# A change to a kernel

A Trainium2 kernel in raw Bass. Each change is traced through the code before it is run; then its result is given, and at the end why.

## The inputs

From the reference program:

~~~python
D_MODEL = 1024
BATCH = 1
SEQ = 256
DEPTH = 2
DEC_BATCH = 1
DEC_SEQ = 32
PAST_LEN = 256
CHUNK = 64
D_RNN = D_MODEL
RNN_BLOCKS = 16
RNN_BW = D_RNN // RNN_BLOCKS
CONV_W = 4
RG_C = 8.0
HEAD_DIM = 64
N_Q_HEADS = D_MODEL // HEAD_DIM
N_KV_HEADS = 2
GQA = N_Q_HEADS // N_KV_HEADS
WINDOW = 128
WIN_CHUNKS = WINDOW // CHUNK
ROPE_THETA = 10000.0
N_EXPERTS = 64
TOP_K = 8
N_GROUPS = 8
TOPK_GROUPS = 4
D_EXPERT = 256
D_SHARED = 256
ROUTED_SCALE = 2.5
MOE_BLOCK = 128
DN_ALPHA = (2 * DEPTH) ** 0.25
DN_BETA = (8 * DEPTH) ** -0.25
LN_EPS = 1e-5
Q_OFF = D_RNN
K_OFF = Q_OFF + N_Q_HEADS * HEAD_DIM
V_OFF = K_OFF + N_KV_HEADS * HEAD_DIM
GR_OFF = V_OFF + N_KV_HEADS * HEAD_DIM
GA_OFF = GR_OFF + D_MODEL
IN_COLS = GA_OFF + D_MODEL
kernel_name = 'hawk_swa_moe_streaming_step'
~~~

The reference program's inputs, by name, type and shape:

~~~text
x_prompt: float32 [1, 256, 1024]
x_sample: float32 [1, 32, 1024]
cache_k: float32 [2, 1, 128, 2, 64]
cache_v: float32 [2, 1, 128, 2, 64]
state_h: float32 [2, 1, 1024]
state_conv: float32 [2, 1, 3, 1024]
w_in: float32 [2, 1024, 4352]
conv_w: float32 [2, 4, 1024]
conv_b: float32 [2, 1024]
w_a: float32 [2, 16, 64, 64]
b_a: float32 [2, 1024]
w_x: float32 [2, 16, 64, 64]
b_x: float32 [2, 1024]
a_param: float32 [2, 1024]
sinks: float32 [2, 16]
w_br_rnn: float32 [2, 1024, 1024]
w_br_attn: float32 [2, 1024, 1024]
w_out: float32 [2, 1024, 1024]
ln1_g: float32 [2, 1024]
ln1_b: float32 [2, 1024]
w_router: float32 [2, 1024, 64]
e_bias: float32 [2, 64]
w1: float32 [2, 64, 1024, 256]
w3: float32 [2, 64, 1024, 256]
w2: float32 [2, 64, 256, 1024]
ws1: float32 [2, 1024, 256]
ws3: float32 [2, 1024, 256]
ws2: float32 [2, 256, 1024]
ln2_g: float32 [2, 1024]
ln2_b: float32 [2, 1024]
~~~

## The kernel

This version passes the check below. Parts that the changes do not touch are left out, as marked.

~~~python
from contextlib import ExitStack
import concourse.bass as bass
from concourse import mybir
F32 = mybir.dt.float32
F32R = mybir.dt.float32r
I32 = mybir.dt.int32
ALU = mybir.AluOpType
ACT = mybir.ActivationFunctionType
AX_X = mybir.AxisListType.X
P = 128
D = 1024
KC = D // P
TP, TS = 256, 32
T = TP + TS
TOK = [(0, 128), (128, 128), (256, 32)]
NT = len(TOK)
HD = 64
NQ = D // HD
NKV = 2
CONV_W = 4
RG_C = 8.0
NE, TOPK, NG, TOPG = 64, 8, 8, 4
EPG = NE // NG
DE = 256
ME = DE // P
ROUTED_SCALE = 2.5
SCALE = HD ** -0.5
WIN = 128
PAST = 256
CHUNK = 64
LN_EPS = 1e-5
Q_OFF, K_OFF = D, 2 * D
V_OFF = K_OFF + NKV * HD
GR_OFF = V_OFF + NKV * HD
GA_OFF = GR_OFF + D
CAP = 64
QUAD = 4
NQUAD = NE // QUAD
MAX_ROUNDS = -(-T // CAP)
XC = (CONV_W - 1) + TP + (CONV_W - 1) + TS
US = TP + (CONV_W - 1)
U = US + TS
V_CW, V_CB, V_BA, V_BX, V_AP, V_G1, V_B1, V_G2, V_B2, V_H0, V_CS = 0, 4, 5, 6, 7, 8, 9, 10, 11, 12, 13
NV = 16
CONSTS = dict(ident=P, upper=P, ones=P, mask=3 * P, cos=T, sin=T, iota=QUAD * CAP, pads=4, thr=MAX_ROUNDS - 1, valid=NT, blank=NT)
# ... lines 46 to 49 left out
NCONST = _n
BIG = 1.0e30
MARK = -3.0e38
Z_RNN, Z_Q, Z_K, Z_V, Z_LRU, Z_GATE, Z_OUT, Z_FILL1, Z_SH2, Z_FILL2, Z_N = 0, 8, 16, 17, 18, 34, 50, 58, 66, 74, 82
Z_HALF = Z_N // 2
Z_FIRST = KC // 2
PIECES = ([("in", 256 * j) for j in range(4)] + [("q", j) for j in range(4)] + [("in", K_OFF)]
# ... lines 57 to 59 left out
ND = len(PIECES)
D_IN, D_Q, D_KV, D_G, D_BR, D_OUT, D_ROUTER = 0, 4, 8, 9, 17, 25, 29
RING = 3
SPLIT = [d for d in range(ND) if d != D_KV and d < D_ROUTER]
DMAS = {"q": 4, "br_attn": 2}
SLOT_INC = [sum(16 * DMAS.get(PIECES[d][0], 1) for d in range(s, ND, RING)) for s in range(RING)]
VECTOR_DMAS, CACHED_DMAS = 11, 6
EXPERTS_AFTER = (D_G, D_G + 2, D_G + 4, D_ROUTER + 2, D_ROUTER + 2, D_ROUTER + 2)
GATES_AHEAD = ((0, 1), (2, 3), (4,))
GATES_WITH = ((5, 6), (7,), (8,), (9, 10), (11,), (12, 13), (14,), (15,))
H_WITH = 2
CH = 133
FREE = 1
def piece_landed(L, d):
    return L * SLOT_INC[d % RING] + sum(16 * DMAS.get(PIECES[x][0], 1) for x in range(d % RING, d + 1, RING))
def z_count(L, i):
    return Z_FIRST + L * Z_HALF + i // 2
def build(nc, inp, out, depth, alpha):
    with ExitStack() as ctx:
        def sb(name, shape, dt=F32, scope=ctx):
            return scope.enter_context(nc.sbuf_tensor(name, shape, dt))
        def sem(name):
            return ctx.enter_context(nc.semaphore(name))
        def low_place(name, shape):
            with ExitStack() as scope:
                return sb(name, shape, F32R, scope)
        ps = ctx.enter_context(nc.psum_tensor("ps", [P, 8, 512], F32))
        cst = sb("cst", [P, NCONST])
        C = {k: cst[:, C_AT[k]:C_AT[k] + w] for k, w in CONSTS.items()}
        ident = C["ident"]
# ... lines 90 to 110 left out
        gate = sb("gate", [P, NT, NE])
        rank = sb("rank", [P, NT, NE])
# ... lines 113 to 124 left out
        S = sb("S", [P, 2, 2, 3 * P], scope=s1)
# ... lines 126 to 144 left out
        s2 = ExitStack()
        xh = sb("xh", [P, NT, D], F32R, scope=s2)
# ... lines 147 to 150 left out
        xg = sb("xg", [P, KC, QUAD * CAP], scope=s2)
        oh = sb("oh", [P, NT, QUAD * CAP], F32R, scope=s2)
        ohT = sb("ohT", [P, 2, T], F32R, scope=s2)
        sil = sb("sil", [P, DE], scope=s2)
        hid = sb("hid", [P, DE], scope=s2)
        hidT = sb("hidT", [P, ME, 2 * CAP], scope=s2)
        s2b = ExitStack()
# ... lines 158 to 166 left out
        score = sb("score", [P, NT, NE], scope=s2b)
# ... lines 168 to 170 left out
        s2b.close()
        yh = sb("yh", [P, 2, D], F32R, scope=s2)
        yl = sb("yl", [P, 2, D], F32R, scope=s2)
        iota = sb("iota_w", [P, QUAD * CAP], scope=s2)
        gsl = sb("gsl", [P, 2], scope=s2)
        ffT = sb("ffT", [P, KC, T], scope=s2)
        s2.close()
# ... lines 178 to 228 left out
        kv_stored = sem("kv_stored")
# ... lines 230 to 255 left out
        score_clear = sem("score_clear")
# ... lines 257 to 262 left out
        sh_silu = sem("sh_silu")
        sh_hid = sem("sh_hid")
        oh_ready = sem("oh_ready")
        xg_full = sem("xg_full")
        xg_kept = sem("xg_kept")
        w13_done = sem("w13_done")
        silu_done = sem("silu_done")
        hid_ready = sem("hid_ready")
        w2_done = sem("w2_done")
        hid_turned = sem("hid_turned")
# ... lines 273 to 275 left out
        ohT_full = sem("ohT_full")
        ohT_ready = sem("ohT_ready")
        c_full = sem("c_full")
        c_added = sem("c_added")
        next_round = sem("next_round")
        wait_carried = {e.engine: sem(f"wait_carried{i}") for i, e in enumerate((nc.sync, nc.gpsimd, nc.tensor, nc.scalar, nc.vector))}
        block = ctx.enter_context(nc.Block())
        def wait_piece_used(eng, L, d):
# ... lines 284 to 304 left out
        def carry_wait(eng):
            eng.sem_inc(wait_carried[eng.engine], 1)
# ... lines 307 to 342 left out
            def load_w13(L, i, es):
                for e in es:
                    at = L * NE + i * QUAD + e
                    for j, w in enumerate(("w1", "w3")):
                        src = inp[w].rearrange("l e (p k) c -> (l e) p (k c)", k=KC)[bass.ds(at, 1)]
                        sp.dma_start(experts[:, e, j, :], src.rearrange("o p x -> p (o x)")).then_inc(w13_in[e], 16)
            def load_w2(L, i, u):
                for e in (2 * u, 2 * u + 1):
                    at = L * NE + i * QUAD + e
                    src = inp["w2"].rearrange("l e (m p) c -> (l e) p m c", p=P)[bass.ds(at, 1)]
                    dst = experts[:, e, 2, :].rearrange("p (m c) -> p m c", m=ME)
                    sp.dma_start(dst, src.rearrange("o p m c -> p (o m) c")).then_inc(w2_in[e], 16)
# ... lines 355 to 388 left out
                def low_parts(f0, f1):
                    for f in range(f0, f1):
                        slot, low = dense[:, SPLIT[f] % RING, :], dense_lo[:, SPLIT[f] % RING, :]
                        for h in range(2):
                            x = slice(h * KC * P, (h + 1) * KC * P)
                            pool.wait_ge(whi_ready, (L * len(SPLIT) + f) * 2 + (h + 1))
                            nc.gpsimd.tensor_tensor(low[:, x], slot[:, x], as_f(whi[:, f % 2, x]), ALU.subtract)\
                                .then_inc(wlo_ready, 1)
# ... lines 397 to 435 left out
        def _(pe):
            mm, transpose = nc.tensor.matmul, nc.tensor.transpose
            def bank_of(L, i):
                pe.wait_ge(z_free[i % 2], z_count(L, i))
                return ps[:, i % 2, :]
            def over_features(bank, d, col, rhs, n):
                w = dense[:, d % RING, :].rearrange("p (k c) -> p k c", k=KC)
                for k in range(KC):
                    last = mm(bank[:, 0:n], w[:, k, col:col + P], rhs(k), start=k == 0, stop=k == KC - 1)
                return last
            def over_parts(L, bank, d, col, hi, lo, ready=None):
                f = SPLIT.index(d)
                w_hi = whi[:, f % 2, :].rearrange("p (k c) -> p k c", k=KC)
                w_lo = dense_lo[:, d % RING, :].rearrange("p (k c) -> p k c", k=KC)
                for k in range(KC):
                    if col == 0 and k % 4 == 0:
                        pe.wait_ge(wlo_ready, (L * len(SPLIT) + f) * 2 + (k // 4 + 1))
                    if ready:
                        ready(k)
# ... lines 455 to 458 left out
            def piece(L, d):
                pe.wait_ge(dense_in[d % RING], piece_landed(L, d))
            def fill_xT(wait):
                for c in range(KC):
                    wait(c)
                    for t, (at, n) in enumerate(TOK):
                        last = transpose(ps[:, c % 2, at:at + n], tok[0:n, t, c * P:c * P + P], ident[0:n, 0:n])
                    last.then_inc(z_ready[c % 2], 1)
            def to_tokens(src):
                for t, (at, n) in enumerate(TOK):
                    for h in range(2):
                        for c in range(4):
                            last = transpose(ps[0:n, 2 + 2 * t + h, c * P:c * P + P], src[:, 4 * h + c, at:at + n], ident)
                        last.then_inc(tok_ps, 1)
            for s in (w13_done, w2_done, c_full, ohT_full, hid_turned):
                pe.sem_inc(s, FREE)
            pe.wait_ge(ident_in, 16)
            pe.wait_ge(x_in, 32)
            fill_xT(lambda c: pe.wait_ge(z_free[c % 2], c // 2) if c >= 2 else None)
            pe.wait_ge(vectors_in, VECTOR_DMAS * 16)
            pe.wait_ge(cached_in, CACHED_DMAS * 16)
# ... lines 480 to 487 left out
            with pe.Fori(0, depth) as L:
# ... lines 489 to 491 left out
                for m in range(KC):
                    ready = (lambda k: pe.wait_ge(x_lo_ready, L * KC + k + 1)) if m == 0 else None
                    over_parts(L, bank_of(L, Z_RNN + m), D_IN + m // 2, m % 2 * P, x_hi, x_lo, ready).then_inc(z_ready[m % 2], 1)
                for c in range(KC):
# ... lines 496 to 505 left out
                for c in range(KC):
                    pe.wait_ge(u_ready, L * KC + c + 1)
                    for j in range(2):
                        bank = bank_of(L, Z_LRU + 2 * c + j)
                        mm(bank[:, 0:U], wax[:, j, c, :], u_[:, c, :], start=True, stop=True).then_inc(z_ready[j], 1)
                def gate_chunks(ms):
                    for m in ms:
                        over_parts(L, bank_of(L, Z_GATE + m), D_G + m // 2, m % 2 * P, x_hi, x_lo).then_inc(z_ready[m % 2], 1)
                def pair_scores(c):
                    if c == 0:
                        pe.wait_ge(s_exp, L * (KC + 1) + 1)
                    else:
                        pe.wait_ge(s_masked, L * KC + c)
                    for h in range(2):
                        lo, hi = h * HD, h * HD + HD
                        mm(ps[:, 2 + h, 0:TP], qT[lo:hi, c, P:TP], kT[lo:hi, 0:TP], start=True, stop=True)
                        last = mm(ps[:, 2 + h, TP:TP + P], qT[lo:hi, c, 0:P], kT[lo:hi, 0:P], start=True, stop=True)
                    last.then_inc(s_scores, 1)
# ... lines 524 to 557 left out
                def pair_output(c):
                    n = L * (KC + 1) + c + 1
                    pe.wait_ge(s_pT_kept, n + 1)
                    pe.wait_ge(o_ready, n)
                    for h in range(2):
                        lo, hi = h * HD, h * HD + HD
                        pt = PTa[:, c % 2, h, :]
                        mm(ps[lo:hi, 6, P:2 * P], v[:, 0, lo:hi], pt[:, 0:P], start=True, stop=False)
                        mm(ps[lo:hi, 6, P:2 * P], v[:, 1, lo:hi], pt[:, P:2 * P], start=False, stop=True)
                        last = mm(ps[lo:hi, 6, 0:P], v[:, 0, lo:hi], pt[:, 2 * P:3 * P], start=True, stop=True)
                    last.then_inc(s_o, 1)
# ... lines 569 to 616 left out
                def shared_up(j):
                    piece(L, D_ROUTER + 1 + j)
                    for m in range(ME):
                        last = over_features(ps[:, 4 + 2 * j + m, :], D_ROUTER + 1 + j, m * P, xk, T)
                    last.then_inc(sh_ready, 1)
# ... lines 622 to 632 left out
                def shared_down():
                    d = D_ROUTER + 3
                    piece(L, d)
                    pe.wait_ge(sh_hid, (L + 1) * 2)
                    w = dense[:, d % RING, :].rearrange("p (m c) -> p m c", m=ME)
                    for c in range(KC):
                        bank = bank_of(L, Z_SH2 + c)
                        for m in range(ME):
                            last = mm(bank[:, 0:T], w[:, m, c * P:c * P + P], hs[:, m, :], start=m == 0, stop=m == ME - 1)
                        last.then_inc(z_ready[c % 2], 1)
                    for b in range(2):
                        pe.wait_ge(z_free[b], z_count(L, Z_SH2 + KC))
                def gather(n, js=range(4)):
                    pe.wait_ge(oh_ready, n + 1)
                    for j in js:
                        if j >= 2:
                            pe.wait_ge(xg_kept, n * 4 + (j - 1))
                        for k in (2 * j, 2 * j + 1):
                            o = ps[:, j % 2, k % 2 * 256:k % 2 * 256 + 256]
                            x = slice(k * P, k * P + P)
                            if k == 0:
                                pe.wait_ge(xh_ready, (L + 1) * NT)
                                pe.wait_ge(xl_ready, (L + 1) * NT)
                            for t in range(NT - 1):
                                mm(o, xh[:, t, x], oh[:, t, :], start=t == 0, stop=False)
                                mm(o, xl[:, t, x], oh[:, t, :], start=False, stop=False)
                            last = mm(o, xh[0:2 * TS, NT - 1, x], oh[0:2 * TS, NT - 1, :], start=False, stop=True)
                        last.then_inc(xg_full, 1)
                def up(n, u):
                    pe.wait_ge(xg_kept, n * 4 + 4)
                    pe.wait_ge(hidT_ready, FREE + n * 2 + u)
                    for e in (2 * u, 2 * u + 1):
                        pe.wait_ge(w13_in[e], (n + 1) * 32)
                    for k in range(KC):
                        for e in (2 * u, 2 * u + 1):
                            last = mm(ps[e % 2 * CAP:(e % 2 + 1) * CAP, 2, :], xg[:, k, e * CAP:e * CAP + CAP],
                                      experts[:, e, 0:2, k * DE:k * DE + DE], start=k == 0, stop=k == KC - 1)
                    last.then_inc(w13_done, 1)
                def turn(n, u):
                    pe.wait_ge(hid_ready, FREE + n * 2 + u + 1)
                    for m in range(ME):
                        last = transpose(ps[:, 2, m * P:m * P + P], hid[:, m * P:m * P + P], ident)
                    last.then_inc(hid_turned, 1)
                def down(n, u):
                    pe.wait_ge(hidT_ready, FREE + n * 2 + u + 1)
                    pe.wait_ge(yl_ready, FREE + (n * 2 + u) * 2)
                    for e in (2 * u, 2 * u + 1):
                        pe.wait_ge(w2_in[e], (n + 1) * 16)
                    for b in range(2):
                        for m in range(ME):
                            for e in (2 * u, 2 * u + 1):
                                last = mm(ps[e % 2 * CAP:(e % 2 + 1) * CAP, 3 + b, :], hidT[:, m, e % 2 * CAP:(e % 2 + 1) * CAP],
                                          experts[:, e, 2, m * D + b * 512:m * D + b * 512 + 512], start=m == 0, stop=m == ME - 1)
                        last.then_inc(w2_done, 1)
                def slots_to_tokens(n, i, u):
                    pe.wait_ge(ohT_ready, FREE + n * 2 + u)
                    o = oh[:, :, u * P:u * P + P].bitcast(F32)
                    for t, (at, r) in enumerate(TOK):
                        transpose(ps[:, 7, at:at + r], o[0:r, t, :], ident[0:r, 0:r])
                    for t in range(NT):
                        g = gate[:, t, bass.ds(i * QUAD + 2 * u, 2)]
                        last = mm(ps[:, 7, T:T + 2], o[:, t, :], g, start=t == 0, stop=t == NT - 1)
                    last.then_inc(ohT_full, 1)
                def combine(n):
                    pe.wait_ge(ohT_ready, FREE + n * 2 + 2)
                    pe.wait_ge(yl_ready, FREE + n * 4 + 4)
                    for c in range(KC):
                        pe.wait_ge(c_added, FREE + n * KC + max(c - 1, 0))
                        o = ps[:, 5 + c % 2, 0:T]
                        for u in range(2):
                            mm(o, yh[:, u, c * P:c * P + P], ohT[:, u, :], start=u == 0, stop=False)
                            last = mm(o, yl[:, u, c * P:c * P + P], ohT[:, u, :], start=False, stop=u == 1)
                        last.then_inc(c_full, 1)
                def quad(n, i, first=False, last=False):
                    if not first:
                        up(n, 0)
                        combine(n - 1)
                    slots_to_tokens(n, i, 0)
                    turn(n, 0)
                    slots_to_tokens(n, i, 1)
                    down(n, 0)
                    up(n, 1)
                    if not last:
                        gather(n + 1, range(2))
                    turn(n, 1)
                    if not last:
                        gather(n + 1, range(2, 4))
                    down(n, 1)
                def round_of(q, meanwhile=None):
                    gather(q)
                    up(q, 0)
                    if meanwhile:
                        meanwhile()
                    quad(q, 0, first=True)
                    with pe.Fori(1, NQUAD - 1) as i:
                        quad(q + i, i)
                    quad(q + (NQUAD - 1), NQUAD - 1, last=True)
                    combine(q + (NQUAD - 1))
                    pe.reg_add(done, done, NQUAD)
                round_of(pe.snap(done), meanwhile=shared_down)
# ... lines 733 to 736 left out
                with pe.If_ne(rounds_reg, 1), pe.Fori(1, nr):
                    round_of(pe.snap(done))
                pe.wait_ge(c_added, FREE + pe.snap(done) * KC)
                to_tokens(ffT)
                pe.wait_ge(tok_act, (2 * L + 2) * NT)
# ... lines 742 to 747 left out
        def _(act):
            activation = nc.scalar.activation
            act.sem_inc(hidT_ready, FREE)
            def rows_of(w, at, n):
                act.dma_start(raw[at * KC:(at + n) * KC, 0, :, :], w).then_inc(vectors_in, 16)
            rows_of(inp["conv_w"].rearrange("l j (c p) -> (j c) l p", p=P), V_CW, CONV_W)
            for at, name in ((V_CB, "conv_b"), (V_BA, "b_a"), (V_BX, "b_x"), (V_AP, "a_param"), (V_G1, "ln1_g"),
# ... lines 755 to 758 left out
            def z_item(L, i):
                act.wait_ge(z_ready[i % 2], z_count(L, i) + 1)
                return ps[:, i % 2, :]
            for c in range(0, KC, 2):
                act.wait_ge(z_ready[0], c // 2 + 1)
                activation(x_hi[:, c, :], ps[:, 0, 0:T], ACT.Copy).then_inc(x_hi_even, 1)
                activation(xT[:, c, :], ps[:, 0, 0:T], ACT.Copy).then_inc(z_free[0], 1)
            def high_parts(L, f0, f1=None):
                for f in range(f0, f1 or f0 + 1):
                    d = SPLIT[f]
                    act.wait_ge(dense_in[d % RING], piece_landed(L, d))
                    if f >= 2:
                        wait_piece_used(act, L, SPLIT[f - 2])
                    for h in range(2):
                        x = slice(h * KC * P, (h + 1) * KC * P)
                        activation(whi[:, f % 2, x], dense[:, d % RING, x], ACT.Copy).then_inc(whi_ready, 1)
            def norm_rows(L, k):
                def root(t):
                    n = TOK[t][1]
                    act.wait_ge(var_ready, (2 * L + k) * NT + (t + 1))
                    activation(mv[0:n, t, 1:2], mv[0:n, t, 1:2], ACT.Sqrt).then_inc(dev_ready, 1)
# ... lines 780 to 788 left out
            def norm_back(L, g, b, first, split=False):
                for c in range(0, KC, 2):
                    bank = z_item(L, first + c)
                    if split:
                        activation(x_hi[:, c, :], bank[:, 0:T], ACT.Identity, bias=prm[:, b * KC + c:b * KC + c + 1],
                                   scale=prm[:, g * KC + c:g * KC + c + 1]).then_inc(x_hi_even, 1)
                    activation(xT[:, c, :], bank[:, 0:T], ACT.Identity, bias=prm[:, b * KC + c:b * KC + c + 1],
                               scale=prm[:, g * KC + c:g * KC + c + 1]).then_inc(z_free[0], 1)
# ... lines 797 to 801 left out
            with act.Fori(0, depth) as L:
# ... lines 803 to 822 left out
                def keep_gates(ms, high=True):
                    for m in ms:
                        bank = z_item(L, Z_GATE + m)
                        dst = gr_s[:, m, :] if m < KC else ga_s[:, m - KC, :]
                        activation(dst, bank[:, 0:T], ACT.Tanh, scale=0.5).then_inc(z_free[m % 2], 1)
                        if high and m % 2 == 1:
                            high_parts(L, SPLIT.index(D_G) + m // 2 + 2)
# ... lines 830 to 857 left out
                def exponentials(c):
                    w = c % 2
                    act.wait_ge(s_max, L * (KC + 1) + c + 2)
                    for b, (lo, hi) in enumerate(((0, TP), (TP, TP + P))):
                        for h in range(2):
                            x = 2 * b + h
                            activation(S[:, w, h, lo:hi], S[:, w, h, lo:hi], ACT.Exp, bias=ats[:, w, 1, x:x + 1],
                                       scale=SCALE, accum_out=ats[:, w, 2, x:x + 1])
                    activation(ats[:, w, 4, :], ats[:, w, 3, :], ACT.Exp).then_inc(s_exp, 1)
                exponentials(0)
                for c in range(KC):
# ... lines 869 to 880 left out
                    act.wait_ge(s_pT, n + 1)
                    act.wait_ge(s_o, L * (KC + 1) + max(c, 1))
                    activation(PTa[:, w, 0, :], ps[:, 4, 0:3 * P], ACT.Copy)
                    activation(PTa[:, w, 1, :], ps[:, 5, 0:3 * P], ACT.Copy).then_inc(s_pT_kept, 1)
# ... lines 885 to 903 left out
                activation(score[:, 0:2, :], ps[:, 2, 0:2 * NE].rearrange("p (t e) -> p t e", t=2), ACT.Sigmoid)
                activation(score[0:TS, 2, :], ps[0:TS, 2, 2 * NE:3 * NE], ACT.Sigmoid).then_inc(score_ready, 1)
                act.wait_ge(kv_stored, (L + 1) * 64)
                act.wait_ge(sh_ready, L * 2 + 1)
                for m in range(ME):
                    activation(hs[:, m, :], ps[:, 4 + m, 0:T], ACT.Silu).then_inc(sh_silu, 1)
                def keep_gathered(n, js=range(4)):
                    act.wait_ge(w13_done, FREE + n * 2)
                    for j in js:
                        act.wait_ge(xg_full, n * 4 + (j + 1))
                        for k in (2 * j, 2 * j + 1):
                            last = activation(xg[:, k, :], ps[:, j % 2, k % 2 * 256:k % 2 * 256 + 256], ACT.Identity,
                                              bias=gperm[:, 1, k:k + 1], scale=gperm[:, 0, k:k + 1])
                        last.then_inc(xg_kept, 1)
                def silu(n, u):
                    p = n * 2 + u
                    act.wait_ge(w13_done, FREE + p + 1)
                    act.wait_ge(hid_ready, FREE + p)
                    activation(sil[:, :], ps[:, 2, 0:DE], ACT.Silu).then_inc(silu_done, 1)
                def keep_hidden(n, u):
                    p = n * 2 + u
                    act.wait_ge(w2_done, FREE + p * 2)
                    act.wait_ge(hid_turned, FREE + p + 1)
                    activation(hidT[:, :, :].rearrange("p m s -> p (m s)"), ps[:, 2, 0:ME * P], ACT.Copy).then_inc(hidT_ready, 1)
                def high_part(n, u):
                    p = n * 2 + u
                    act.wait_ge(ohT_ready, FREE + p + 1)
                    act.wait_ge(c_full, FREE + n * KC)
                    for b in range(2):
                        act.wait_ge(w2_done, FREE + p * 2 + (b + 1))
                        activation(yh[:, u, 512 * b:512 * b + 512], ps[:, 3 + b, :], ACT.Identity, scale=gsl[:, u:u + 1])\
                            .then_inc(yh_ready, 1)
                def quad(n, last=False):
                    silu(n, 0)
                    keep_hidden(n, 0)
                    high_part(n, 0)
                    silu(n, 1)
                    if not last:
                        keep_gathered(n + 1, range(2))
                    keep_hidden(n, 1)
                    if not last:
                        keep_gathered(n + 1, range(2, 4))
                    high_part(n, 1)
                def round_of(q):
                    keep_gathered(q)
                    with act.Fori(0, NQUAD - 1) as i:
                        quad(q + i)
                    quad(q + (NQUAD - 1), last=True)
                    act.reg_add(done, done, NQUAD)
# ... lines 953 to 957 left out
                with act.If_ne(rounds_reg, 1), act.Fori(1, nr):
                    round_of(act.snap(done))
                act.wait_ge(w2_done, FREE + act.snap(done) * 4)
                act.reg_mov(layer_reg, L)
                with act.If_ne(layer_reg, depth - 1):
# ... lines 963 to 969 left out
        def _(dve):
            V = nc.vector
            steps = [0]
            before = [0]
            def link(ins, plain=False):
                steps[0] += 1
                ins.then_inc(own, 1)
                dve.wait_ge(own, before[0] + steps[0])
                if plain:
                    carry_wait(dve)
            def z_item(L, i):
                dve.wait_ge(z_ready[i % 2], z_count(L, i) + 1)
                return ps[:, i % 2, :]
            for s in (hid_ready, yl_ready, ohT_ready, c_added):
                dve.sem_inc(s, FREE)
            def low_x(n, c):
                for c in (c - 1, c):
                    dve.wait_ge(x_hi_odd if c % 2 else x_hi_even, n * (KC // 2) + (c // 2 + 1))
                    dve.wait_ge(z_free[c % 2], Z_FIRST - KC // 2 + n * Z_HALF + (c // 2 + 1))
                    V.tensor_tensor(x_lo[:, c, :], xT[:, c, :], as_f(x_hi[:, c, :]), ALU.subtract).then_inc(x_lo_ready, 1)
# ... lines 990 to 999 left out
            def stats(L, k, eps):
                count = [(2 * L + k) * 4 * NT]
                def stat(ins, plain=False):
                    count[0] += 1
                    ins.then_inc(stat_own, 1)
                    dve.wait_ge(stat_own, count[0])
                    if plain:
                        carry_wait(dve)
                def moments(t, n):
                    for h in range(2):
                        dve.wait_ge(tok_ps, (2 * L + k) * 2 * NT + (2 * t + h + 1))
                        stat(V.bn_stats(stats_of[0:n, t, h, :], ps[0:n, 2 + 2 * t + h, :]), plain=h == 1)
                    stat(V.bn_aggr(mv[0:n, t, :], stats_of[0:n, t, :, :]))
                    V.tensor_scalar(mv[0:n, t, 1:2], mv[0:n, t, 1:2], eps, None, ALU.add).then_inc(var_ready, 1)
                def deviation(t, n):
                    dve.wait_ge(dev_ready, (2 * L + k) * NT + (t + 1))
                    stat(V.reciprocal(mv[0:n, t, 1:2], mv[0:n, t, 1:2]))
                    V.scalar_tensor_tensor(mv[0:n, t, 0:1], mv[0:n, t, 0:1], -1.0, mv[0:n, t, 1:2], ALU.mult, ALU.mult)\
                        .then_inc(norm_set, 1)
                for t, (at, n) in enumerate(TOK):
                    moments(t, n)
                    if t > 0:
                        deviation(t - 1, TOK[t - 1][1])
                t, n = NT - 1, TOK[-1][1]
                deviation(t, n)
                dve.wait_ge(norm_set, (2 * L + k + 1) * NT)
                V.tensor_scalar(tok[0:n, t, 0:512], ps[0:n, 2 + 2 * t, :], mv[0:n, t, 1:2], mv[0:n, t, 0:1],
                                ALU.mult, ALU.add).then_inc(tok_dve, 1)
            def norm_back(L, g, b, first, split=False):
                for c in range(1, KC, 2):
                    bank = z_item(L, first + c)
                    if split:
                        V.tensor_scalar(x_hi[:, c, :], bank[:, 0:T], prm[:, g * KC + c:g * KC + c + 1],
                                        prm[:, b * KC + c:b * KC + c + 1], ALU.mult, ALU.add).then_inc(x_hi_odd, 1)
                    V.tensor_scalar(xT[:, c, :], bank[:, 0:T], prm[:, g * KC + c:g * KC + c + 1],
                                    prm[:, b * KC + c:b * KC + c + 1], ALU.mult, ALU.add).then_inc(z_free[1], 1)
                    if split:
                        low_x(L + 1, c)
# ... lines 1038 to 1040 left out
            with dve.Fori(0, depth) as L:
# ... lines 1042 to 1106 left out
                def soften(w, sinks, n):
                    m, nm, dif = ats[:, w, 0, :], ats[:, w, 1, :], ats[:, w, 3, :]
                    link(V.scalar_tensor_tensor(m, m, SCALE, sinks, ALU.mult, ALU.max))
                    link(V.tensor_scalar(nm, m, -1.0, None, ALU.mult))
                    V.tensor_tensor(dif, sinks, nm, ALU.add).then_inc(s_max, 1)
                def normalise(w, parts, n):
                    dve.wait_ge(s_exp, n)
                    den, rd = ats[:, w, 2, :], ats[:, w, 0, :]
                    link(V.tensor_tensor(den, den, ats[:, w, 4, :], ALU.add))
                    link(V.reciprocal(rd, den))
                    for x, s in enumerate(parts):
                        last = V.tensor_scalar(s, s, rd[:, x:x + 1], None, ALU.mult)
                    last.then_inc(s_norm, 1)
# ... lines 1120 to 1136 left out
                def mask_and_max(c):
                    w = c % 2
                    dve.wait_ge(s_scores, L * (KC + 1) + c + 2)
                    dve.wait_ge(s_pT, L * (KC + 1) + max(c, 1))
                    for h in range(2):
                        last = V.tensor_tensor(S[:, w, h, :], ps[:, 2 + h, 0:3 * P], C["mask"], ALU.add)
                    last.then_inc(s_masked, 1)
                    dve.wait_ge(s_masked, L * KC + c + 1)
                    V.tensor_reduce(ats[:, w, 0, 0:2], S[:, w, :, 0:TP], AX_X, ALU.max)
                    link(V.tensor_reduce(ats[:, w, 0, 2:4], S[:, w, :, TP:TP + P], AX_X, ALU.max))
                    soften(w, sinkP[:, c, :, :].rearrange("p b h -> p (b h)"), n)
# ... lines 1148 to 1159 left out
                def keep_output(c):
                    dve.wait_ge(s_o, L * (KC + 1) + c + 2)
                    V.tensor_copy(qT[:, c, 0:TP], ps[:, 6, 0:TP]).then_inc(o_ready, 1)
# ... lines 1163 to 1185 left out
                def low_merged(m):
                    dve.wait_ge(m_hi_ready, L * KC + m + 1)
                    V.tensor_tensor(m_lo[:, m, :], mT[:, m, :], as_f(m_hi[:, m, :]), ALU.subtract).then_inc(m_lo_ready, 1)
# ... lines 1189 to 1199 left out
                    V.scalar_tensor_tensor(yP[:, m, :], xT[:, m, :], 2.0 * alpha, bank[:, 0:T], ALU.mult, ALU.add)\
                        .then_inc(z_free[m % 2], 1)
                stats(L, 0, 4.0 * LN_EPS)
                V.memset(score[:, 2, :], 0.0).then_inc(score_clear, 1)
                norm_back(L, V_G1, V_B1, Z_FILL1)
                for t, (at, n) in enumerate(TOK):
                    dve.wait_ge(xh_ready, L * NT + t + 1)
                    low = xl[:, t, :] if t < NT - 1 else xh[TS:2 * TS, t, :]
                    V.tensor_tensor(low.rearrange("p (k f) -> p f k", k=KC),
                                    tok[0:n, t, :].rearrange("p (f k) -> p f k", k=KC),
                                    xh[0:n, t, :].bitcast(F32).rearrange("p (k f) -> p f k", k=KC), ALU.subtract)\
                        .then_inc(xl_ready, 1)
                dve.wait_ge(kv_stored, (L + 1) * 64)
                b3 = lambda x, k: x.rearrange("p (o k) -> p o k", o=1).to_broadcast((P, NT, k))
                V.tensor_copy(gsp[:, :, 8:12], b3(C["pads"], 4))
                V.tensor_copy(tr[:, :, 4:8], b3(C["pads"], 4))
# ... lines 1216 to 1242 left out
                valid = C["valid"].rearrange("p (t o) -> p t o", o=1)
                V.tensor_tensor(sel[:, :, :], rt2[:, :, :], valid.to_broadcast((P, NT, NE)), ALU.mult).then_inc(sel_ready, 1)
                dve.wait_ge(sel_ready, L + 1)
                link(V.tensor_tensor(gate[:, :, :], score[:, :, :], sel[:, :, :], ALU.mult))
# ... lines 1247 to 1249 left out
                rb = rs[:, 0:NT].rearrange("p (t o) -> p t o", o=1).to_broadcast((P, NT, NE))
                V.scalar_tensor_tensor(gate[:, :, :], gate[:, :, :], ROUTED_SCALE, rb, ALU.mult, ALU.mult).then_inc(gate_ready, 1)
                dve.wait_ge(ranks, L + 1)
                link(V.scalar_tensor_tensor(rank[:, :, :], ps[:, 3, 0:NT * NE].rearrange("p (t e) -> p t e", t=NT), 1.0,
                                            sel[:, :, :], ALU.add, ALU.mult))
                link(V.tensor_scalar(rank[:, :, :], rank[:, :, :], -1.0, None, ALU.add))
                V.tensor_copy(rank[TS:2 * TS, NT - 1, :], rank[0:TS, NT - 1, :])
                link(V.tensor_copy(iota[:, :], C["iota"]))
                def one_hot(n, i):
                    dve.wait_ge(ohT_full, FREE + n * 2)
                    shape = (P, NT, QUAD, CAP)
                    a = iota[:, :].rearrange("p (o e s) -> p o e s", o=1, e=QUAD).to_broadcast(shape)
                    b = rank[:, :, bass.ds(i * QUAD, QUAD)].rearrange("p t (e o) -> p t e o", o=1).to_broadcast(shape)
                    V.tensor_tensor(oh[:, :, :].rearrange("p t (e s) -> p t e s", e=QUAD), a, b, ALU.is_equal)\
                        .then_inc(oh_ready, 1)
                def hidden(n, u):
                    p = n * 2 + u
                    dve.wait_ge(silu_done, p + 1)
                    dve.wait_ge(hid_turned, FREE + p)
                    V.tensor_tensor(hid[:, :], ps[:, 2, DE:2 * DE], sil[:, :], ALU.mult).then_inc(hid_ready, 1)
                def keep_turned(n, u):
                    dve.wait_ge(ohT_full, FREE + n * 2 + (u + 1))
                    V.tensor_copy(gsl[0:CAP, u:u + 1], ps[0:CAP, 7, T:T + 1])
                    V.tensor_copy(gsl[CAP:P, u:u + 1], ps[CAP:P, 7, T + 1:T + 2])
                    V.tensor_copy(ohT[:, u, :], ps[:, 7, 0:T]).then_inc(ohT_ready, 1)
                def low_part(n, u):
                    p = n * 2 + u
                    for b in range(2):
                        dve.wait_ge(yh_ready, p * 2 + (b + 1))
                        x = slice(512 * b, 512 * b + 512)
                        V.scalar_tensor_tensor(yl[:, u, x], ps[:, 3 + b, :], gsl[:, u:u + 1], yh[:, u, x].bitcast(F32),
                                               ALU.mult, ALU.subtract).then_inc(yl_ready, 1)
                def add_output(n):
                    dve.wait_ge(c_added, FREE + n * KC)
                    for c in range(KC):
                        dve.wait_ge(c_full, FREE + n * KC + (c + 1))
                        V.tensor_tensor(ffT[:, c, :], ps[:, 5 + c % 2, 0:T], ffT[:, c, :], ALU.add).then_inc(c_added, 1)
                def quad(n, i, first=False, last=False, hidden0=True):
                    if hidden0:
                        hidden(n, 0)
                    if not first:
                        add_output(n - 1)
                    keep_turned(n, 0)
                    keep_turned(n, 1)
                    if not last:
                        one_hot(n + 1, i + 1)
                    low_part(n, 0)
                    hidden(n, 1)
                    low_part(n, 1)
                def meanwhile():
                    link(V.tensor_reduce(rs[:, 4:5], ps[:, 3, NT * NE:(NT + 1) * NE], AX_X, ALU.max))
                    link(V.tensor_scalar(rt[:, 0, 0:MAX_ROUNDS - 1], C["thr"], rs[:, 4:5], None, ALU.is_lt))
                    link(V.tensor_reduce(rs[:, 5:6], rt[:, 0, 0:MAX_ROUNDS - 1], AX_X, ALU.add))
                    V.tensor_scalar(rounds[:, 0:1], rs[:, 5:6], 1.0, None, ALU.add).then_inc(rounds_set, 1)
                    dve.wait_ge(rounds_set, L + 1)
                    dve.wait_ge(sh_ready, L * 2 + 2)
                    for m in range(ME):
                        dve.wait_ge(sh_silu, L * ME + m + 1)
                        V.tensor_tensor(hs[:, m, :], ps[:, 6 + m, 0:T], hs[:, m, :], ALU.mult).then_inc(sh_hid, 1)
                    hidden(q, 0)
                    for c in range(KC):
                        bank = z_item(L, Z_SH2 + c)
                        V.scalar_tensor_tensor(ffT[:, c, :], xT[:, c, :], alpha, bank[:, 0:T], ALU.mult, ALU.add)\
                            .then_inc(z_free[c % 2], 1)
                    for b in range(2):
                        dve.wait_ge(z_free[b], z_count(L, Z_SH2 + KC))
                def round_of(q, first=False):
                    one_hot(q, 0)
                    if first:
                        meanwhile()
                    quad(q, 0, first=True, hidden0=not first)
                    with dve.Fori(1, NQUAD - 1) as i:
                        quad(q + i, i)
                    quad(q + (NQUAD - 1), NQUAD - 1, last=True)
                    add_output(q + (NQUAD - 1))
                    V.tensor_scalar(iota[:, :], iota[:, :], float(CAP), None, ALU.add).then_inc(next_round, NQUAD)
                    dve.wait_ge(next_round, q + NQUAD)
                    dve.reg_add(done, done, NQUAD)
                q = dve.snap(done)
# ... lines 1329 to 1367 left out
def kernel(**inputs):
# ... lines 1369 to 1375 left out
    inp = {k: nc.dram_tensor("in_" + k, a.shape, mybir.dt.from_np(a.dtype), kind="ExternalInput").ap() for k, a in arrays.items()}
# ... lines 1377 to 1380 left out
    out = {k: nc.dram_tensor("out_" + k, s, F32, kind="ExternalOutput").ap() for k, s in shapes.items()}
# ... lines 1382 to 1385 left out
~~~

## The check

Each version is built for the chip and then run in the instruction-level simulator with its race detector on. The run must end, and the outputs must be finite and agree with the reference within bounds. A version can fail by a data race, a semaphore race, a deadlock, NaN or inf, wrong values, a read of memory that it has not written, or a refusal by the build. The simulator fills memory that was never written with NaN and refuses most reads of bytes that still belong to an earlier tile.

## Change 1, to the kernel above

~~~diff
--- before.py
+++ after.py
@@ -34,6 +34,7 @@
 GR_OFF = V_OFF + NKV * HD
 GA_OFF = GR_OFF + D
 CAP = 64
+SWAP = (0, 1, 5, 6)
 QUAD = 4
 NQUAD = NE // QUAD
 MAX_ROUNDS = -(-T // CAP)
@@ -151,7 +152,7 @@
         xg = sb("xg", [P, KC, QUAD * CAP], scope=s2)
         oh = sb("oh", [P, NT, QUAD * CAP], F32R, scope=s2)
         ohT = sb("ohT", [P, 2, T], F32R, scope=s2)
-        sil = sb("sil", [P, DE], scope=s2)
+        og = sb("og", [P, NT, QUAD * CAP], scope=s2)
         hid = sb("hid", [P, DE], scope=s2)
         hidT = sb("hidT", [P, ME, 2 * CAP], scope=s2)
         s2b = ExitStack()
@@ -171,7 +172,6 @@
         s2b.close()
         yh = sb("yh", [P, 2, D], F32R, scope=s2)
         yl = sb("yl", [P, 2, D], F32R, scope=s2)
-        iota = sb("iota_w", [P, QUAD * CAP], scope=s2)
         gsl = sb("gsl", [P, 2], scope=s2)
         ffT = sb("ffT", [P, KC, T], scope=s2)
         s2.close()
@@ -263,6 +263,7 @@
         sh_silu = sem("sh_silu")
         sh_hid = sem("sh_hid")
         oh_ready = sem("oh_ready")
+        og_ready = sem("og_ready")
         xg_full = sem("xg_full")
         xg_kept = sem("xg_kept")
         w13_done = sem("w13_done")
@@ -470,7 +471,7 @@
                         for c in range(4):
                             last = transpose(ps[0:n, 2 + 2 * t + h, c * P:c * P + P], src[:, 4 * h + c, at:at + n], ident)
                         last.then_inc(tok_ps, 1)
-            for s in (w13_done, w2_done, c_full, ohT_full, hid_turned):
+            for s in (w13_done, w2_done, c_full, ohT_full, hid_turned, xg_full):
                 pe.sem_inc(s, FREE)
             pe.wait_ge(ident_in, 16)
             pe.wait_ge(x_in, 32)
@@ -642,21 +643,22 @@
                         last.then_inc(z_ready[c % 2], 1)
                     for b in range(2):
                         pe.wait_ge(z_free[b], z_count(L, Z_SH2 + KC))
-                def gather(n, js=range(4)):
+                def gather(n, added, js=range(4)):
                     pe.wait_ge(oh_ready, n + 1)
+                    pe.wait_ge(c_added, FREE + added * KC)
                     for j in js:
-                        if j >= 2:
-                            pe.wait_ge(xg_kept, n * 4 + (j - 1))
                         for k in (2 * j, 2 * j + 1):
-                            o = ps[:, j % 2, k % 2 * 256:k % 2 * 256 + 256]
+                            o = ps[:, SWAP[j], k % 2 * 256:k % 2 * 256 + 256]
                             x = slice(k * P, k * P + P)
                             if k == 0:
                                 pe.wait_ge(xh_ready, (L + 1) * NT)
                                 pe.wait_ge(xl_ready, (L + 1) * NT)
+                            if k == 4:
+                                pe.wait_ge(sh_hid, (L + 1) * ME)
                             for t in range(NT - 1):
                                 mm(o, xh[:, t, x], oh[:, t, :], start=t == 0, stop=False)
                                 mm(o, xl[:, t, x], oh[:, t, :], start=False, stop=False)
-                            last = mm(o, xh[0:2 * TS, NT - 1, x], oh[0:2 * TS, NT - 1, :], start=False, stop=True)
+                            last = mm(o, xh[:, NT - 1, x], oh[:, NT - 1, :], start=False, stop=True)
                         last.then_inc(xg_full, 1)
                 def up(n, u):
                     pe.wait_ge(xg_kept, n * 4 + 4)
@@ -684,49 +686,49 @@
                                 last = mm(ps[e % 2 * CAP:(e % 2 + 1) * CAP, 3 + b, :], hidT[:, m, e % 2 * CAP:(e % 2 + 1) * CAP],
                                           experts[:, e, 2, m * D + b * 512:m * D + b * 512 + 512], start=m == 0, stop=m == ME - 1)
                         last.then_inc(w2_done, 1)
-                def slots_to_tokens(n, i, u):
+                def slots_to_tokens(n, u):
+                    pe.wait_ge(og_ready, n + 1)
                     pe.wait_ge(ohT_ready, FREE + n * 2 + u)
-                    o = oh[:, :, u * P:u * P + P].bitcast(F32)
-                    for t, (at, r) in enumerate(TOK):
-                        transpose(ps[:, 7, at:at + r], o[0:r, t, :], ident[0:r, 0:r])
                     for t in range(NT):
-                        g = gate[:, t, bass.ds(i * QUAD + 2 * u, 2)]
-                        last = mm(ps[:, 7, T:T + 2], o[:, t, :], g, start=t == 0, stop=t == NT - 1)
+                        last = transpose(ps[:, 7, t * P:t * P + P], og[:, t, u * P:u * P + P], ident)
                     last.then_inc(ohT_full, 1)
-                def combine(n):
+                def combine(n, cs=range(KC)):
                     pe.wait_ge(ohT_ready, FREE + n * 2 + 2)
                     pe.wait_ge(yl_ready, FREE + n * 4 + 4)
-                    for c in range(KC):
-                        pe.wait_ge(c_added, FREE + n * KC + max(c - 1, 0))
-                        o = ps[:, 5 + c % 2, 0:T]
+                    for c in cs:
+                        if c >= len(SWAP):
+                            pe.wait_ge(c_added, FREE + n * KC + c - len(SWAP) + 1)
+                        o = ps[:, SWAP[c % len(SWAP)], 0:T]
                         for u in range(2):
                             mm(o, yh[:, u, c * P:c * P + P], ohT[:, u, :], start=u == 0, stop=False)
                             last = mm(o, yl[:, u, c * P:c * P + P], ohT[:, u, :], start=False, stop=u == 1)
                         last.then_inc(c_full, 1)
-                def quad(n, i, first=False, last=False):
+                def quad(n, first=False, last=False):
                     if not first:
                         up(n, 0)
-                        combine(n - 1)
-                    slots_to_tokens(n, i, 0)
+                        combine(n - 1, range(0, 4))
                     turn(n, 0)
-                    slots_to_tokens(n, i, 1)
+                    if not first:
+                        combine(n - 1, range(4, KC))
+                    slots_to_tokens(n, 0)
                     down(n, 0)
                     up(n, 1)
                     if not last:
-                        gather(n + 1, range(2))
+                        gather(n + 1, n, range(2))
                     turn(n, 1)
                     if not last:
-                        gather(n + 1, range(2, 4))
+                        gather(n + 1, n, range(2, 4))
+                    slots_to_tokens(n, 1)
                     down(n, 1)
                 def round_of(q, meanwhile=None):
-                    gather(q)
+                    gather(q, q)
                     up(q, 0)
                     if meanwhile:
                         meanwhile()
-                    quad(q, 0, first=True)
+                    quad(q, first=True)
                     with pe.Fori(1, NQUAD - 1) as i:
-                        quad(q + i, i)
-                    quad(q + (NQUAD - 1), NQUAD - 1, last=True)
+                        quad(q + i)
+                    quad(q + (NQUAD - 1), last=True)
                     combine(q + (NQUAD - 1))
                     pe.reg_add(done, done, NQUAD)
                 round_of(pe.snap(done), meanwhile=shared_down)
@@ -910,16 +912,16 @@
                 def keep_gathered(n, js=range(4)):
                     act.wait_ge(w13_done, FREE + n * 2)
                     for j in js:
-                        act.wait_ge(xg_full, n * 4 + (j + 1))
+                        act.wait_ge(xg_full, FREE + n * 4 + (j + 1))
                         for k in (2 * j, 2 * j + 1):
-                            last = activation(xg[:, k, :], ps[:, j % 2, k % 2 * 256:k % 2 * 256 + 256], ACT.Identity,
+                            last = activation(xg[:, k, :], ps[:, SWAP[j], k % 2 * 256:k % 2 * 256 + 256], ACT.Identity,
                                               bias=gperm[:, 1, k:k + 1], scale=gperm[:, 0, k:k + 1])
                         last.then_inc(xg_kept, 1)
                 def silu(n, u):
                     p = n * 2 + u
                     act.wait_ge(w13_done, FREE + p + 1)
-                    act.wait_ge(hid_ready, FREE + p)
-                    activation(sil[:, :], ps[:, 2, 0:DE], ACT.Silu).then_inc(silu_done, 1)
+                    act.wait_ge(hid_turned, FREE + p)
+                    activation(hid[:, :], ps[:, 2, 0:DE], ACT.Silu).then_inc(silu_done, 1)
                 def keep_hidden(n, u):
                     p = n * 2 + u
                     act.wait_ge(w2_done, FREE + p * 2)
@@ -1200,7 +1202,9 @@
                     V.scalar_tensor_tensor(yP[:, m, :], xT[:, m, :], 2.0 * alpha, bank[:, 0:T], ALU.mult, ALU.add)\
                         .then_inc(z_free[m % 2], 1)
                 stats(L, 0, 4.0 * LN_EPS)
+                dve.wait_ge(kv_stored, (L + 1) * 64)
                 V.memset(score[:, 2, :], 0.0).then_inc(score_clear, 1)
+                V.memset(xh[2 * TS:P, NT - 1, :].bitcast(F32), 0.0)
                 norm_back(L, V_G1, V_B1, Z_FILL1)
                 for t, (at, n) in enumerate(TOK):
                     dve.wait_ge(xh_ready, L * NT + t + 1)
@@ -1209,7 +1213,6 @@
                                     tok[0:n, t, :].rearrange("p (f k) -> p f k", k=KC),
                                     xh[0:n, t, :].bitcast(F32).rearrange("p (k f) -> p f k", k=KC), ALU.subtract)\
                         .then_inc(xl_ready, 1)
-                dve.wait_ge(kv_stored, (L + 1) * 64)
                 b3 = lambda x, k: x.rearrange("p (o k) -> p o k", o=1).to_broadcast((P, NT, k))
                 V.tensor_copy(gsp[:, :, 8:12], b3(C["pads"], 4))
                 V.tensor_copy(tr[:, :, 4:8], b3(C["pads"], 4))
@@ -1253,25 +1256,29 @@
                 link(V.scalar_tensor_tensor(rank[:, :, :], ps[:, 3, 0:NT * NE].rearrange("p (t e) -> p t e", t=NT), 1.0,
                                             sel[:, :, :], ALU.add, ALU.mult))
                 link(V.tensor_scalar(rank[:, :, :], rank[:, :, :], -1.0, None, ALU.add))
-                V.tensor_copy(rank[TS:2 * TS, NT - 1, :], rank[0:TS, NT - 1, :])
-                link(V.tensor_copy(iota[:, :], C["iota"]))
+                link(V.tensor_copy(rank[TS:2 * TS, NT - 1, :], rank[0:TS, NT - 1, :]))
                 def one_hot(n, i):
-                    dve.wait_ge(ohT_full, FREE + n * 2)
+                    dve.wait_ge(xg_full, FREE + n * 4)
                     shape = (P, NT, QUAD, CAP)
-                    a = iota[:, :].rearrange("p (o e s) -> p o e s", o=1, e=QUAD).to_broadcast(shape)
+                    a = C["iota"].rearrange("p (o e s) -> p o e s", o=1, e=QUAD).to_broadcast(shape)
                     b = rank[:, :, bass.ds(i * QUAD, QUAD)].rearrange("p t (e o) -> p t e o", o=1).to_broadcast(shape)
                     V.tensor_tensor(oh[:, :, :].rearrange("p t (e s) -> p t e s", e=QUAD), a, b, ALU.is_equal)\
                         .then_inc(oh_ready, 1)
+                def gated(n, i):
+                    dve.wait_ge(oh_ready, n + 1)
+                    dve.wait_ge(ohT_full, FREE + n * 2)
+                    shape = (P, NT, QUAD, CAP)
+                    a = oh[:, :, :].bitcast(F32).rearrange("p t (e s) -> p t e s", e=QUAD)
+                    b = gate[:, :, bass.ds(i * QUAD, QUAD)].rearrange("p t (e o) -> p t e o", o=1).to_broadcast(shape)
+                    V.tensor_tensor(og[:, :, :].rearrange("p t (e s) -> p t e s", e=QUAD), a, b, ALU.mult).then_inc(og_ready, 1)
                 def hidden(n, u):
                     p = n * 2 + u
                     dve.wait_ge(silu_done, p + 1)
-                    dve.wait_ge(hid_turned, FREE + p)
-                    V.tensor_tensor(hid[:, :], ps[:, 2, DE:2 * DE], sil[:, :], ALU.mult).then_inc(hid_ready, 1)
+                    V.tensor_tensor(hid[:, :], ps[:, 2, DE:2 * DE], hid[:, :], ALU.mult).then_inc(hid_ready, 1)
                 def keep_turned(n, u):
                     dve.wait_ge(ohT_full, FREE + n * 2 + (u + 1))
-                    V.tensor_copy(gsl[0:CAP, u:u + 1], ps[0:CAP, 7, T:T + 1])
-                    V.tensor_copy(gsl[CAP:P, u:u + 1], ps[CAP:P, 7, T + 1:T + 2])
-                    V.tensor_copy(ohT[:, u, :], ps[:, 7, 0:T]).then_inc(ohT_ready, 1)
+                    V.tensor_reduce(gsl[:, u:u + 1], ps[:, 7, 0:T], AX_X, ALU.add)
+                    V.tensor_scalar(ohT[:, u, :], ps[:, 7, 0:T], 0.0, None, ALU.is_gt).then_inc(ohT_ready, 1)
                 def low_part(n, u):
                     p = n * 2 + u
                     for b in range(2):
@@ -1283,18 +1290,20 @@
                     dve.wait_ge(c_added, FREE + n * KC)
                     for c in range(KC):
                         dve.wait_ge(c_full, FREE + n * KC + (c + 1))
-                        V.tensor_tensor(ffT[:, c, :], ps[:, 5 + c % 2, 0:T], ffT[:, c, :], ALU.add).then_inc(c_added, 1)
+                        V.tensor_tensor(ffT[:, c, :], ps[:, SWAP[c % len(SWAP)], 0:T], ffT[:, c, :], ALU.add).then_inc(c_added, 1)
                 def quad(n, i, first=False, last=False, hidden0=True):
                     if hidden0:
                         hidden(n, 0)
                     if not first:
                         add_output(n - 1)
                     keep_turned(n, 0)
-                    keep_turned(n, 1)
                     if not last:
                         one_hot(n + 1, i + 1)
                     low_part(n, 0)
                     hidden(n, 1)
+                    keep_turned(n, 1)
+                    if not last:
+                        gated(n + 1, i + 1)
                     low_part(n, 1)
                 def meanwhile():
                     link(V.tensor_reduce(rs[:, 4:5], ps[:, 3, NT * NE:(NT + 1) * NE], AX_X, ALU.max))
@@ -1315,6 +1324,7 @@
                         dve.wait_ge(z_free[b], z_count(L, Z_SH2 + KC))
                 def round_of(q, first=False):
                     one_hot(q, 0)
+                    gated(q, 0)
                     if first:
                         meanwhile()
                     quad(q, 0, first=True, hidden0=not first)
@@ -1322,7 +1332,7 @@
                         quad(q + i, i)
                     quad(q + (NQUAD - 1), NQUAD - 1, last=True)
                     add_output(q + (NQUAD - 1))
-                    V.tensor_scalar(iota[:, :], iota[:, :], float(CAP), None, ALU.add).then_inc(next_round, NQUAD)
+                    V.tensor_scalar(rank[:, :, :], rank[:, :, :], -float(CAP), None, ALU.add).then_inc(next_round, NQUAD)
                     dve.wait_ge(next_round, q + NQUAD)
                     dve.reg_add(done, done, NQUAD)
                 q = dve.snap(done)
~~~

### Trace

1. Hunks in order.
   - `SWAP = (0, 1, 5, 6)` is new.
   - `sil` becomes `og` [P,3,256] in scope s2; `iota` is dropped; `og_ready` is new.
   - PE adds FREE to `xg_full`.
   - `gather` uses banks 0, 1, 5, 6, takes `added`, waits `c_added` and `sh_hid`, drops its `xg_kept` wait, and contracts 128 rows in tile 2.
   - `slots_to_tokens` transposes `og` into bank 7.
   - `combine` uses SWAP banks, split 0..3 and 4..7; PE `quad` is reordered.
   - ACT takes the new banks; `silu` writes `hid`.
   - DVE moves the `kv_stored` wait earlier, clears `xh` rows 64..127 of tile 2, adds `gated`, reduces `gsl`, builds `ohT` with is_gt, and subtracts CAP from `rank`.

2. Space. `og` is 3072 B against 1024 B for `sil`; `iota_w` gives back 1024 B after s2b closes. Growth is 2 KiB at the s2b peak and 1 KiB at the `ffT` end. The total cannot be formed because allocation lines are left out.

3. Do `xh` rows 64..127 and matching `oh` rows hold numbers? The new memset writes `xh[2 * TS:P, NT - 1, :]`; rows 0..31 and 32..63 are the high part and `low`. DVE issues the memset before the subtractions that raise `xl_ready`, and `gather` waits `(L + 1) * NT` there. DVE is a strict FIFO. `rank` covers all P rows, with `sel` zero on invalid rows, so rank is -1 and `oh` is 0. The product is 0 times 0.

4. Does the memset strike a live alias? It follows `stats`, which waited for PE transposes issued after the out projection, and the moved `wait_ge(kv_stored, (L + 1) * 64)`. The previous layer's gathers ended before its `to_tokens`. ACT's score writes sit behind `score_clear`, now after that wait too. The place of the kv stores on their queue is left out; ACT already waits for them with no later DVE work shown as their source.

5. The iota replacement. Round 0 compares rank with constant slots 0..63; the next round uses rank-64. An unselected -1 becomes -65 and never matches. The decrement raises `next_round` by 16 and DVE waits `q + NQUAD` before the next `one_hot`. The rank is rebuilt each layer. Equivalent to the old iota+64.

6. `gated`: og = oh * gate. Row 32..63 of tile 2 has oh ones copied for the low part. Would these leave a second entry? Gate is score times sel, both zero there (`score[:, 2, :]` is cleared, `valid` masks sel). The normalising lines 1247 to 1249 are left out; the old matmul multiplied the same rows into gsl, where a NaN would already have spread. So og is 0 there.

7. Bank 7. Three transposes write columns 0..127, 128..255, 256..383 (1536 B, within 2 KiB). Tokens 256..287 sit in columns 256..287, so `ps[:, 7, 0:T]` is exact. Partition is the slot, 64 per expert. Each slot has at most one token, so the sum is its gate, and is_gt 0 is 1 for a selected token since gates are positive sigmoid products. Operands are legal: DVE reading one PSUM tensor.

8. Bank 7 ordering. `slots_to_tokens(n,0)` waits ohT_ready 1+2n; the one for u=1 waits 1+2n+1, after keep_turned(n,0). og is rewritten by gated(n+1) after `ohT_full` >= 1+2(n+1), i.e. both transposes of n. oh is rewritten after xg_full >= 1+4(n+1), all four gathers of n; its other reader, gated(n), precedes og_ready, which PE awaited before the ohT_full that keep_turned(n,0) awaits. n=0: xg_full 1, ohT_full 1, both met by FREE.

9. Banks 5 and 6 on the first gather. ACT reads bank 5 in the shared Silu, DVE reads 6 and 7 in `hs`. `if k == 4: pe.wait_ge(sh_hid, (L + 1) * ME)` gives 2 in layer 0, and each hs product follows its sh_silu. Cycle? DVE raises sh_hid in `meanwhile` before `hidden(q, 0)`, and ACT does Silu before keep_gathered. shared_up must precede round_of, as shared_down needs its result. No cycle.

10. Bank reuse in the middle, n=5. combine(4, 0..3) follows up(5,0), which waits xg_kept 24, so ACT has emptied all gathered banks of 5; gather(5, 4) had waited c_added 1+4*8, so combine(3) is drained. c=4 waits 1+4*8+1: bank 0 of c=0 is added. c=7 waits for four adds. gather(6, 5) waits 1+40, which add_output(4) completes.

11. The last quad has no gather, so what protects combine(15) c=0..3 from undrained combine(14) c=4..7? It waits yl_ready 1+15*4+4. DVE raises that in low_part(15,1), after add_output(14) on the same FIFO queue. Drained. The next round's gather(16,16) waits c_added 1+128, and to_tokens waits the same kind of count.

12. `hid` in place. silu(p) waits hid_turned 1+p, so turn p-1 has read hid, and that turn awaited hidden p-1. hidden(p) waits silu_done p+1; turn(p) waits hid_ready 1+p+1. The removed `hid_ready` wait is implied. Bank 2 is rewritten by up only after hidT_ready.

13. Deadlock walk for n, middle trip. PE: up(n,0), combine 0..3, turn needs hidden(n,0), which DVE does first; combine 4..7 needs adds DVE does next; slots(n,0) needs og_ready n+1 from the previous trip; down(n,0); up(n,1) needs keep_hidden(n,0). DVE: keep_turned(n,0), one_hot(n+1), low_part(n,0), hidden(n,1). PE gather(n+1) needs that one_hot; turn(n,1) needs hidden; slots(n,1) follows. DVE then keep_turned(n,1), gated(n+1), low_part(n,1). ACT keeps gathers 0,1 before keep_hidden(n,1), whose turn follows those gathers on PE. It closes. First trip: gated(q,0) follows one_hot(q,0). Last trip: gather, one_hot and gated are all skipped together.

14. ohT and gsl overwrite. keep_turned(n,0) comes after add_output(n-1), hence after all combine matmuls of n-1; gsl's ACT readers finished before the yh_ready counts low_part(n-1) waited. ACT reads gsl after ohT_ready, raised by the next DVE instruction after the reduce. keep_turned(n,1) is likewise later still.

15. DVE same-engine reads: the rank copy now has its own `link`, replacing the one on the removed iota copy; gate is several linked instructions old when gated reads it. The memset through a `bitcast(F32)` of an F32R tile is zero bits, and the Trainium skill does not say how a builder treats it.

16. Forecast: no fault found. The riskiest new access is gather into banks 5 and 6, closed by `pe.wait_ge(sh_hid, (L + 1) * ME)` and `pe.wait_ge(c_added, FREE + added * KC)`. What remains is space, the unseen kv-store order, and the bitcast memset. A pass is expected.

Verdict before the run: it passes the check (chance of passing: 77 in 100).

### Result

The version passed the check. It also gave the right result on a Trainium2 chip.

## Why change 1 passed

A near version failed with a data race:

~~~text
RaceCondition: Single-core race (core 0)
WRITE(score) without proper synchronization with prior op READ(v) that updates kv_stored to 32, but this WRITE only waited on kv_stored >= 0. The prior op is SDMA packets on SWDGE queue 0 (qPoolDynamic) engines 0,1,2,3,4,5,6,7,8,9,10,11,12,13,14,15 (#11 on engine 0).
Prior Instruction I-638 :  PL DMACopy out=[dt.float32@out_v_sample_set:R[Pool_tmp_636][[128, 32], [1, 128]], R64[Pool_bcreg1_lo:Pool_bcreg1_hi]] in=[dt.float32@v_set+256:[[384, 32], [1, 128]], R64[Pool_bcreg1_lo:Pool_bcreg1_hi]] queue=qPoolDynamic mode=Copy oob_is_err=True cce_op=AluOpType.bypass single_packet=False ant_dge_precooked=False  update:S[kv_stored]+=16
[cut]
~~~

From that version to this one:

~~~diff
--- before.py
+++ after.py
@@ -690,6 +690,6 @@
                     pe.wait_ge(og_ready, n + 1)
                     pe.wait_ge(ohT_ready, FREE + n * 2 + u)
-                    for t, (at, r) in enumerate(TOK):
-                        last = transpose(ps[:, 7, at:at + r], og[:, t, u * P:u * P + P], ident[:, 0:r])
+                    for t in range(NT):
+                        last = transpose(ps[:, 7, t * P:t * P + P], og[:, t, u * P:u * P + P], ident)
                     last.then_inc(ohT_full, 1)
                 def combine(n, cs=range(KC)):
@@ -1203,4 +1203,5 @@
                         .then_inc(z_free[m % 2], 1)
                 stats(L, 0, 4.0 * LN_EPS)
+                dve.wait_ge(kv_stored, (L + 1) * 64)
                 V.memset(score[:, 2, :], 0.0).then_inc(score_clear, 1)
                 V.memset(xh[2 * TS:P, NT - 1, :].bitcast(F32), 0.0)
@@ -1213,5 +1214,4 @@
                                     xh[0:n, t, :].bitcast(F32).rearrange("p (k f) -> p f k", k=KC), ALU.subtract)\
                         .then_inc(xl_ready, 1)
-                dve.wait_ge(kv_stored, (L + 1) * 64)
                 b3 = lambda x, k: x.rearrange("p (o k) -> p o k", o=1).to_broadcast((P, NT, k))
                 V.tensor_copy(gsp[:, :, 8:12], b3(C["pads"], 4))
@@ -1291,5 +1291,5 @@
                     for c in range(KC):
                         dve.wait_ge(c_full, FREE + n * KC + (c + 1))
-                        V.tensor_tensor(ffT[:, c, :], ps[:, 5 + c % 2, 0:T], ffT[:, c, :], ALU.add).then_inc(c_added, 1)
+                        V.tensor_tensor(ffT[:, c, :], ps[:, SWAP[c % len(SWAP)], 0:T], ffT[:, c, :], ALU.add).then_inc(c_added, 1)
                 def quad(n, i, first=False, last=False, hidden0=True):
                     if hidden0:
~~~

The easiest place to break was the write of `score`: ACT's writes to it wait for the `score_clear` that `V.memset(score[:, 2, :], 0.0)` raises. `score` reuses attention storage. In the near version this memset came before `dve.wait_ge(kv_stored, (L + 1) * 64)`. Its message names the pair: the write of `score` waited only on `kv_stored >= 0`, while a Pool-queue DMA raising that semaphore to 32 could still be reading `v` for `out_v_sample_set`.

This version puts the same wait directly after `stats` and ahead of the memset. In layer 0 it demands the full 64, so the DMA's read has finished. The deciding rule comes from the message and the code, and the DMA page agrees: only the full completion count shows that a transfer is done.

The original kernel also cleared `score` before the wait and passed. There `sil` took 1024 bytes ahead of `score`, where `og` takes 3072, so the score region likely moved 2048 bytes and came to overlap the part of `v` that the DMA reads. The allocation lines that would settle this are left out.

The changed bank choices hold too. Gathers into banks 5 and 6 wait for `sh_hid` at `(L + 1) * ME`, later gathers wait for `c_added`, and from c = 4 on `combine` waits for the add that empties the SWAP bank; for c = 0 to 3 the gather's `c_added` wait or, with no gather between, `yl_ready` covers it. The near version's `add_output` still read bank `5 + c % 2` while `combine` wrote the SWAP banks; the diff mends that second fault as well, which the message does not report.

The trace in hindsight. Step 4 decided it: it saw that the moved `kv_stored` wait stands ahead of the `score` memset and asked about a live alias. It did not connect the 2048 bytes that `og` adds before `score` with the need for that move, and step 16 ranked the gather banks as riskiest instead. Step 4 rested on left-out lines for the wait on `score_clear` and the place of the kv stores; steps 2 and 6 also name left-out lines. The pass settles the three doubts of step 16: space, the kv-store order, and the memset through `bitcast(F32)`. The chip result, stated separately, also came out right.

To carry over. When a change resizes a buffer in a scope that reuses earlier storage, check every later buffer in that scope against outstanding DMA reads of the old storage, and check that its first write, even a memset, follows the wait for their full count.
